# A change to a kernel

A Trainium2 kernel in raw Bass. Each change is traced through the code before it is run; then its result is given, and at the end why.

## The inputs

From the reference program:

~~~python
D_MODEL = 1024
BATCH = 1
SEQ = 256
DEPTH = 2
ATTN_HEAD_DIM = 64
ATTN_HEADS = D_MODEL // 256
ATTN_V_DIM = 2 * ATTN_HEAD_DIM
ATTN_QK_WIDTH = ATTN_HEADS * 2 * ATTN_HEAD_DIM
ATTN_V_WIDTH = ATTN_HEADS * ATTN_V_DIM
Q_BLOCK = 128
ROPE_THETA = 10000.0
SSM_GROUP_CH = 16
SSM_GROUPS = D_MODEL // 32
SSM_WIDTH = SSM_GROUPS * SSM_GROUP_CH
SSM_STATE = 64
SSM_DT_MIN = 1e-3
SSM_DT_MAX = 1e-1
N_BRANCHES = 2
OFF_K = ATTN_QK_WIDTH
OFF_V = OFF_K + ATTN_QK_WIDTH
OFF_U = OFF_V + ATTN_V_WIDTH
OFF_G = OFF_U + SSM_WIDTH
IN_WIDTH = OFF_G + N_BRANCHES * D_MODEL
D_FF = 256 * ((8 * D_MODEL // 3 + 255) // 256)
N_EXPERTS = 8
TOP_K = 2
MOE_BLOCK = 256
RMS_EPS = 1e-6
kernel_name = "hybrid_diffattn_s5_moe_encoder"
_drawn_inputs = setup_inputs
def setup_inputs(seed: int = 0) -> dict:
    key = jax.random.key(seed)
    ks = iter(jax.random.split(key, 40))
    f32 = jnp.float32
    n_dense = (DEPTH + 1) // 2
    n_moe = DEPTH // 2
    def nrm(shape, scale):
        return jax.random.normal(next(ks), shape, f32) * scale
    def gain(shape):
        return 1.0 + nrm(shape, 0.02)
    ssm_p = (DEPTH, 2, SSM_GROUPS, SSM_STATE)
    n_idx = jnp.arange(SSM_STATE, dtype=f32)
    return {
        "x": nrm((BATCH, SEQ, D_MODEL), 1.0),
        "norm_mix": gain((DEPTH, D_MODEL)),
        "w_in": nrm((DEPTH, D_MODEL, IN_WIDTH), D_MODEL ** -0.5),
        "attn_lambda": nrm((DEPTH, 4, ATTN_HEAD_DIM), 0.1),
        "attn_subln": gain((DEPTH, ATTN_V_DIM)),
        "ssm_lam_re": -0.5 + nrm(ssm_p, 0.01),
        "ssm_lam_im": math.pi * n_idx + nrm(ssm_p, 0.01),
        "ssm_log_dt": jax.random.uniform(next(ks), (DEPTH, 2, SSM_GROUPS), f32,
                                         math.log(SSM_DT_MIN), math.log(SSM_DT_MAX)),
        "ssm_b_re": nrm((DEPTH, 2, SSM_GROUPS, SSM_STATE, SSM_GROUP_CH), (2 * SSM_GROUP_CH) ** -0.5),
        "ssm_b_im": nrm((DEPTH, 2, SSM_GROUPS, SSM_STATE, SSM_GROUP_CH), (2 * SSM_GROUP_CH) ** -0.5),
        "ssm_c_re": nrm((DEPTH, 2, SSM_GROUPS, SSM_GROUP_CH, SSM_STATE), (2 * SSM_STATE) ** -0.5),
        "ssm_c_im": nrm((DEPTH, 2, SSM_GROUPS, SSM_GROUP_CH, SSM_STATE), (2 * SSM_STATE) ** -0.5),
        "ssm_d": nrm((DEPTH, SSM_WIDTH), 1.0),
        "w_glu": nrm((DEPTH, SSM_WIDTH, SSM_WIDTH), SSM_WIDTH ** -0.5),
        "w_branch": nrm((DEPTH, N_BRANCHES, ATTN_V_WIDTH, D_MODEL), ATTN_V_WIDTH ** -0.5),
        "w_out": nrm((DEPTH, D_MODEL, D_MODEL), D_MODEL ** -0.5),
        "norm_ffn": gain((DEPTH, D_MODEL)),
        "ffn_w1": nrm((n_dense, D_MODEL, D_FF), D_MODEL ** -0.5),
        "ffn_w3": nrm((n_dense, D_MODEL, D_FF), D_MODEL ** -0.5),
        "ffn_w2": nrm((n_dense, D_FF, D_MODEL), D_FF ** -0.5),
        "moe_router": nrm((n_moe, D_MODEL, N_EXPERTS), D_MODEL ** -0.5),
        "moe_w1": nrm((n_moe, N_EXPERTS, D_MODEL, D_FF), D_MODEL ** -0.5),
        "moe_w3": nrm((n_moe, N_EXPERTS, D_MODEL, D_FF), D_MODEL ** -0.5),
        "moe_w2": nrm((n_moe, N_EXPERTS, D_FF, D_MODEL), D_FF ** -0.5),
        "norm_final": gain((D_MODEL,)),
    }
def setup_inputs(seed=0):
    import zlib
    import numpy as np
    out = dict(_drawn_inputs(seed))
    spreads = {}
    factors = {}
    for name, (base, spread) in spreads.items():
        noise = np.random.default_rng([zlib.crc32(name.encode()), seed]).standard_normal(out[name].shape)
        drawn = base * np.exp(spread * noise) if base else spread * noise
        out[name] = __import__('jax').numpy.asarray(drawn.astype(out[name].dtype))
    for name, factor in factors.items():
        out[name] = (out[name] * factor).astype(out[name].dtype)
    return out
~~~

## The kernel

This version passes the check below. Parts that the changes do not touch are left out, as marked.

~~~python
import math
import concourse.bass as bass
from concourse import mybir
from contextlib import ExitStack
P = 128
SEQ, D = 256, 1024
TH = SEQ // P
KD = D // P
HEADS, HD = 4, 64
WA = HEADS * 2 * HD
NGATE = 2
IN_WIDTH = 4 * WA + NGATE * D
# ... lines 13 to 21 left out
NCH = D_FF // FC
MIX_TILES, FFN_TILES = 25, 3 * NCH
T_FFN0 = MIX_TILES
T_MIX1 = T_FFN0 + FFN_TILES
# ... lines 26 to 32 stand in the diff
W_IN_ORDER = (("u", "v", "q", "k", "g0", "g1", "g2", "g3"),) * 2
LOOP_PROJ = ((0, 1, 2, 3, 4, 5, 6, 7),) * 2
def mixer_turns():
# ... lines 36 to 48 left out
    return {name: n for n, name in enumerate(names)}
TURN = mixer_turns()
AT_ORDER = {name: n for n, name in enumerate(
# ... lines 52 to 55 left out
EC, NEC = 512, 6
# ... lines 57 to 68 left out
STEP_AT = [len(FIRST_TILES) + sum(len(STEPS[i % NEC]) for i in range(c)) for c in range(NEC + 2)]
PJ_PER_LAYER = 15
class Order:
    def __init__(self, eng, sem):
        self.eng, self.sem, self.n, self.turn, self.per = eng, sem, 0, None, 0
    def step(self, ins):
        ins.then_inc(self.sem, 1)
        self.n += 1
        self.eng.wait_ge(self.sem, self.n if self.turn is None else self.turn * self.per + self.n)
    def loop(self, turn, per):
        self.turn, self.per, self.start = turn, per, self.n
# ... lines 80 to 84 left out
def build(nc, x, norm_mix, w_in, attn_lambda, attn_subln, ssm_lam_re, ssm_lam_im, ssm_log_dt, ssm_b_re, ssm_b_im,
          ssm_c_re, ssm_c_im, ssm_d, w_glu, w_branch, w_out, norm_ffn, ffn_w1, ffn_w3, ffn_w2, moe_router,
          moe_w1, moe_w3, moe_w2, norm_final, consts, out):
    f32, f32r, i32, u32 = mybir.dt.float32, mybir.dt.float32r, mybir.dt.int32, mybir.dt.uint32
    ACT, ALU, AX = mybir.ActivationFunctionType, mybir.AluOpType, mybir.AxisListType
    MUL, ADD, SUB = ALU.mult, ALU.add, ALU.subtract
    ctx = ExitStack()
    with ctx:
        def sb(name, shape, dt=f32):
            return ctx.enter_context(nc.sbuf_tensor(name, shape, dt))
        def sem(name):
            return ctx.enter_context(nc.semaphore(name))
        raw = sb("raw", [P, RAWS, TW])
        hi = sb("hi", [P, SPLITS, TW], f32r)
        lo = sb("lo", [P, SPLITS, TW], f32r)
        at_hi = sb("at_hi", [P, KD, SEQ], f32r)
        at_lo = sb("at_lo", [P, KD, SEQ], f32r)
        ht_hi = sb("ht_hi", [P, 2, SEQ], f32r)
        ht_lo = sb("ht_lo", [P, 2, SEQ], f32r)
        xres = sb("xres", [P, TH, D])
        gates = sb("gates", [P, TH, NGATE, D])
        qk = sb("qk", [P, 2, TH, WA])
        vreg = sb("vreg", [P, TH, WA])
        ureg = sb("ureg", [P, TH, WA])
        areg = sb("areg", [P, TH, WA])
        cst = sb("cst", [P, C_END])
        par = sb("par", [P, 7, 64])
        subln = sb("subln", [P, 2, P])
        small = sb("small", [P, 128])
        with nc.sbuf_tensor("php_last", [P, 256], f32) as php_last:
            pass
        gate_store = sb("gate_store", [P, SEQ], f32r)
# ... lines 117 to 124 stand in the diff
        gain = areg[:, :, :].rearrange("p t c -> p (t c)")
        gflat = gates[:, :, :, :].rearrange("p t g d -> p (t g d)")
        ssm = raw[:, 3:RAWS, :].rearrange("p s w -> p (s w)")
# ... lines 128 to 164 left out
        banks = [ctx.enter_context(nc.psum_tensor(f"bank{i}", [P, 512], f32)) for i in range(8)]
        PJ, PY, PV, TR = banks[0:2], banks[2:4], banks[4:6], banks[6:8]
# ... lines 167 to 193 left out
        s_ready, tg_ready, s2_ready, gate_ready, m_ready, x_added = (sem("s_ready"), sem("tg_ready"), sem("s2_ready"),
                                                                     sem("gate_ready"), sem("m_ready"), sem("x_added"))
# ... lines 196 to 200 left out
        sel_ready, pos_full, routed, final_ready, stored = (sem("sel_ready"), sem("pos_full"), sem("routed"),
                                                            sem("final_ready"), sem("stored"))
        gate_exp, router_in, place_ready, pg_full, gt_ready = (sem("gate_exp"), sem("router_in"), sem("place_ready"),
                                                               sem("pg_full"), sem("gt_ready"))
        ye_hi_ready = sem("ye_hi_ready")
        xe_full, xe_hi_ready, xe_lo_ready, ye_ready, comb_full = (sem("xe_full"), sem("xe_hi_ready"), sem("xe_lo_ready"),
                                                                  sem("ye_ready"), sem("comb_full"))
# ... lines 208 to 210 left out
        rows_zero, rows_out, slot_full, slot_ready, xg_in = (sem("rows_zero"), sem("rows_out"), sem("slot_full"),
                                                             sem("slot_ready"), sem("xg_in"))
# ... lines 213 to 247 left out
        u_flat = ureg[:, :, :].rearrange("p t c -> p (t c)")
# ... lines 249 to 299 left out
        r_tab = piece(488, 5)
# ... lines 301 to 304 left out
        place = vreg[:, 1, 0:256].rearrange("p (t s) -> p t s", t=2)
        dskip = small[:, 96:128].rearrange("p (l q) -> p l q", l=2)
        zero_mark = small[:, 92:93]
        root_mark = small[:, 22:23]
        ht_rows_hi = ht_hi[:, :, :].rearrange("p f s -> p (f s)").rearrange("p (f s) -> p f s", s=P)
        ht_rows_lo = ht_lo[:, :, :].rearrange("p f s -> p (f s)").rearrange("p (f s) -> p f s", s=P)
        gate_t = gate_store[:, :].rearrange("p (t c) -> p t c", t=TH)
        dve_mark, power_mark = small[:, 20:21], small[:, 21:22]
        dve_rows, sel_early, inv_ready = sem("dve_rows"), sem("sel_early"), sem("inv_ready")
# ... lines 314 to 319 stand in the diff
                      w1t[:, r1, 4 * m:4 * m + 4, :].unsqueeze(2).broadcast_to([P, 4, 2, 16]),
                      w16t[:, r16, 4 * m:4 * m + 4, :].unsqueeze(3).broadcast_to([P, 4, 2, 16]), MUL)
# ... lines 322 to 324 left out
        def product(tt, own, dst, src, j0, re, im, temps, conj):
# ... lines 326 to 337 left out
            for q0, q1, aps in dst:
                tt(aps[0], t1[:, 0, q0:q1], t2[:, 0, q0:q1], ADD if conj else SUB)
# ... lines 340 to 370 left out
        def place_in_step(c, kind):
            return STEP_AT[c] + [k for k, _ in STEPS[c % NEC]].index(kind)
# ... lines 373 to 384 left out
        def _(sp):
            sp.dma_start(cst[:, C_ID:C_ID + P], consts[:, C_ID:C_ID + P]).then_inc(ident_in, 16)
# ... lines 387 to 432 left out
            def mixer(l):
                t = T_MIX[l]
                for n in (W_IN_COLUMN[name] for name in W_IN_ORDER[l]):
                    for kh in range(2):
                        static_tile(t, lambda s: split_k(s, w_in[l, :, :], 4 * kh, 512 * n, 512))
                        t += 1
                        if t == 2:
                            sp.dma_start(cst[:, C_TRI:C_END], consts[:, C_TRI:C_END]).then_inc(loads, 16)
# ... lines 441 to 459 left out
            with sp.Fori(0, NCH - 1) as c:
                for i, (kind, ahead) in enumerate((("a", 1), ("b", 1), ("c", 0))):
                    slot = raw_slot(T_FFN0 + 2 + i)
                    sp.wait_ge(lo_ready, 3 * c + (T_FFN0 + 2 + i - 2))
                    if kind == "c":
                        dst = raw[:, slot, :].rearrange("p (f c) -> p f c", c=D)
                        for f in range(2):
                            sp.dma_start(dst[:, f, :], f2[bass.ds(c * FC + f * P, P), :]).then_inc(raw_full[slot], 16)
# ... lines 468 to 475 left out
            def expert(turn, here, after):
                for j in range(AHEAD, FFN_TILES + AHEAD):
# ... lines 478 to 482 left out
                    sp.wait_ge(lo_ready, turn * FFN_TILES + (T_MOE + j - RAWS + 1))
# ... lines 484 to 490 left out
            sp.wait_ge(routed, 1)
# ... lines 492 to 506 left out
        def _(pe):
            def mm(o, a, b, start, stop):
                return pe.matmul(o, a, b, start=start, stop=stop)
# ... lines 510 to 524 left out
            def proj(t, l, i, k0, first, last, between=None, rows=None):
                pe.wait_ge(lo_ready, t + 1)
                s = t % SPLITS
                for th in range(TH):
                    if rows is not None:
                        pe.wait_ge(at_lo_ready, at_count(l, rows[0], 2 * th + rows[1]))
                    if first and i == PJ_PER_LAYER - 1:
                        pe.wait_ge(x_added, 8 * l + th + 1)
# ... lines 533 to 764 left out
            def up2(c, a_tile, a_slot, b_tile, b_slot):
# ... lines 766 to 770 left out
                for th in range(TH):
                    if c is None:
                        if th == 1:
                            norm_t(0, "h", 1)
                        pe.wait_ge(x_added, 3 + th)
# ... lines 776 to 841 left out
            mm(bank[:, 16:24], ones, sel[:, 1, :], False, True).then_inc(pos_full, 1)
# ... lines 843 to 849 left out
            def slot_rows(b):
                pe.wait_ge(place_ready, b + 2)
                pe.wait_ge(gt_ready, b + 1)
                for th in range(TH):
                    m = mm(TR[1][:, 0:1], place[:, th, :], cst[:, C_ROW + th:C_ROW + th + 1], th == 0, th == 1)
                m.then_inc(slot_full, 1)
            def rows_t(b):
                pe.wait_ge(xg_in, b * 16 + 16)
                for k in range(KD):
                    m = pe.transpose(banks[4 + k // 4][:, (k % 4) * P:(k % 4 + 1) * P], xg[:, k * P:(k + 1) * P], ident)
                    if k % 4 == 3:
                        m.then_inc(xe_full, 1)
            def up(b, at, bank, half):
                s = (T_MOE + at) % SPLITS
                pe.wait_ge(lo_ready, b * FFN_TILES + (T_MOE + at + 1))
                for k in range(4):
                    m = three(bank[:, :], at_hi[:, 4 * half + k, 0:P], at_lo[:, 4 * half + k, 0:P],
                              hi[:, s, k * 512:(k + 1) * 512], lo[:, s, k * 512:(k + 1) * 512],
                              half == 0 and k == 0, half == 1 and k == 3)
# ... lines 869 to 876 stand in the diff
            def down(b, c, at, kind):
                s = (T_MOE + at) % SPLITS
                pe.wait_ge(lo_ready, b * FFN_TILES + (T_MOE + at + 1))
                pe.wait_ge(ht_lo_ready, b * NEC + (NCH + c + 1))
                if c == NEC:
                    pe.wait_ge(ye_ready, b + 1)
                f0 = 2 if kind == "w2b" else 0
                for f in range(2):
                    for n in range(2):
                        m = three(banks[2 + n][:, :], ht_rows_hi[:, f0 + f, :], ht_rows_lo[:, f0 + f, :],
                                  hi[:, s, f * D + n * 512:f * D + (n + 1) * 512],
                                  lo[:, s, f * D + n * 512:f * D + (n + 1) * 512],
                                  c % NEC == 0 and f0 + f == 0, c == NEC - 1 and f == 1)
                m.then_inc(tile_used, 1)
            def last_down(b):
                s = (T_MOE + FFN_TILES - 1) % SPLITS
                pe.wait_ge(lo_ready, b * FFN_TILES + (T_MOE + FFN_TILES))
                pe.wait_ge(ht_lo_ready, b * NEC + (NCH + NEC))
                for n in range(2):
                    for f in range(2):
                        m = three(banks[2 + n][:, :], ht_rows_hi[:, f, :], ht_rows_lo[:, f, :],
                                  hi[:, s, f * D + n * 512:f * D + (n + 1) * 512],
                                  lo[:, s, f * D + n * 512:f * D + (n + 1) * 512], False, f == 1)
                    m.then_inc(tail_half, 1)
            def last_combine(b):
                pe.wait_ge(gt_ready, b + 1)
                for n in range(2):
                    pe.wait_ge(tail_lo, n + 1)
                    for th in range(TH):
# ... lines 906 to 920 stand in the diff
                    m = mm(TR[1][:, TH * P:TH * P + 1], place[:, th, :], column[:, 1, th:th + 1], th == 0, th == 1)
                m.then_inc(pg_full, 1)
            def expert_step(b, c, final=False):
                for n, (kind, chunk) in enumerate(STEPS[c % NEC]):
                    at = STEP_AT[c] + n
                    if final and kind == "w2":
# ... lines 927 to 934 stand in the diff
                                pe.wait_ge(h_done, b * NEC + (2 * NCH + c + 1))
                                pe.wait_ge(xe_lo_ready, 2 * b + 3)
# ... lines 937 to 940 left out
                        up(b, at, PJ[1] if kind[:2] == "w3" else PJ[0], 0 if kind[-1] == "a" else 1)
                    if n == 0:
                        hidden_t(b, c)
                        if c == 3 and not final:
                            slot_rows(b)
# ... lines 946 to 952 stand in the diff
                pe.wait_ge(xe_lo_ready, half + 1)
                up(0, half, PJ[0], half)
# ... lines 955 to 957 left out
            last = pe.value_load(table[0:1, 0:1], min_val=NE - 1, max_val=MAXB - 1)
# ... lines 959 to 965 left out
        def _(act):
            own = Order(act, act_own)
            def split(t, full_sem, full, src, slot, after=True):
                act.wait_ge(full_sem, full)
                if after:
                    act.wait_ge(tile_used, t - (SPLITS - 1))
                act.activation(hi[:, slot, :], src, ACT.Copy).then_inc(hi_ready, 1)
# ... lines 973 to 978 left out
            def at_part(l, kind, g, k0, kn, c0, scale=1.0):
                bank = wait_turn(act, (l, kind, g))
                act.activation(at_hi[:, k0:k0 + kn, c0:c0 + P], bank[:, 0:kn * P].rearrange("p (k c) -> p k c", k=kn),
                               ACT.Copy, scale=scale).then_inc(at_hi_ready, 1)
            def squares(n, added=None):
                for th in range(TH):
                    if added is not None:
                        act.wait_ge(x_added, added + th + 1)
# ... lines 987 to 997 left out
            def evac(name, dst, bank_cols=512):
                bank = wait_turn(act, name)
                act.activation(dst, bank[:, 0:bank_cols], ACT.Copy).then_inc(tr_free[TURN[name] % 2], 1)
            def from_pj(l, i, tile, dst, func, scale=1.0, view=None):
                for th in range(TH):
# ... lines 1003 to 1008 left out
                    act.activation(dst(th), src, func, scale=factor).then_inc(pj_free[th], 1)
# ... lines 1010 to 1015 left out
            def scale_second(l, j):
                act.wait_ge(factor_ready, 8 * l + j + 1)
                act.activation(second, TR[TURN[(l, "sc", j)] % 2][:, SEQ:2 * SEQ], ACT.Copy, scale=col(C1)).then_inc(second_scaled, 1)
            def weights_back(l, j):
                act.wait_ge(wt_tr, 8 * l + j + 1)
                act.activation(wdiff_t, TR[TURN[(l, "o", j)] % 2][:, 0:2 * P].rearrange("p (t q) -> p t q", t=2),
                               ACT.Copy).then_inc(wt_ready, 1)
# ... lines 1023 to 1044 left out
            def inner_copies(l):
                act.wait_ge(rot_ready, 4 * l + 4)
                for b, bank in enumerate(PY):
                    act.wait_ge(kc_full, 2 * l + b + 1)
                    act.activation(kc[:, 4 * b:4 * b + 4, :], bank[:, 0:448].rearrange("p (q c) -> p q c", q=4),
                                   ACT.Copy).then_inc(kc_ready, 1)
            def scan_tables(l, m):
# ... lines 1052 to 1054 left out
                act.activation(decay[m % 2][:, :, 1:64],
                               par[:, RAD4, 32 * l + 4 * m:32 * l + 4 * m + 4].unsqueeze(2).broadcast_to([P, 4, 63]),
                               ACT.Copy).then_inc(decay_ready, 1)
# ... lines 1058 to 1066 left out
            def mixer(l):
# ... lines 1068 to 1072 left out
                else:
# ... lines 1074 to 1086 left out
                    act.activation(row(R_sh), row(R_red), ACT.Sin, scale=0.5).then_inc(act_par, 1)
# ... lines 1088 to 1119 left out
                for s in range(8):
# ... lines 1121 to 1128 left out
                    if s == 7:
                        act.wait_ge(y_done, DUOS * (l + 1))
                        for half in range(2):
                            act.activation(s4[:, 512 * half:512 * half + 512], PY[half][:, :], ACT.Gelu).then_inc(gelu_ready, 1)
# ... lines 1133 to 1138 left out
                for th in range(TH):
                    act.wait_ge(chan_full, 2 * l + th + 1)
                    act.activation(at_hi[:, 4:8, th * P:(th + 1) * P], PV[th][:, :].rearrange("p (k s) -> p k s", k=4),
                                   ACT.Copy).then_inc(at_hi_ready, 1)
# ... lines 1143 to 1145 left out
                for th in range(TH):
                    act.wait_ge(at_lo_ready, at_count(l, "sa", th))
                    act.activation(s_t[:, :, th * P:(th + 1) * P], PV[th][:, :].rearrange("p (k s) -> p k s", k=4),
                                   ACT.Copy).then_inc(s_ready, 1)
# ... lines 1150 to 1178 left out
                if l == 1:
                    act.wait_ge(router_in, 16)
                    act.activation(router_parts[:, :, 0:NE], router, ACT.Copy).then_inc(router_hi_ready, 1)
# ... lines 1182 to 1185 left out
            def evac_heads(l, kind, th, dst):
                bank = wait_turn(act, (l, kind, th))
                act.activation(dst[:, :, th * P:(th + 1) * P], bank[:, :].rearrange("p (h s) -> p h s", h=HEADS), ACT.Copy,
                               scale=-(HD ** -0.5) if kind == "q" else 1.0).then_inc(tr_free[TURN[(l, kind, th)] % 2], 1)
# ... lines 1190 to 1197 left out
            def silu2(full0, used1):
                for th in range(TH):
                    act.wait_ge(h_full if th == 0 else tile_used, full0 if th == 0 else used1)
                    act.activation(v_flat[:, th * FC:(th + 1) * FC], PJ[th][:, 0:FC], ACT.Silu,
                                   scale=inverse(th)).then_inc(g_ready, 1)
            def hidden_hi(n, cols):
                act.wait_ge(ht_tr, n)
                act.activation(ht_hi[:, :, 0:cols], TR[0][:, 0:2 * cols].rearrange("p (f s) -> p f s", f=2),
                               ACT.Copy).then_inc(ht_hi_ready, 1)
# ... lines 1207 to 1223 left out
            hidden_hi(NCH, SEQ)
# ... lines 1225 to 1228 left out
            def gathered(n):
                for g in range(2):
                    act.wait_ge(xe_full, 2 * n + (g - 1))
                    act.activation(at_hi[:, 4 * g:4 * g + 4, 0:P], banks[4 + g][:, :].rearrange("p (k c) -> p k c", k=4),
                                   ACT.Copy).then_inc(xe_hi_ready, 1)
            def silu(b, c):
                act.wait_ge(tile_used, b * FFN_TILES + (T_MOE + gate_last(c) + 1))
                act.activation(v_flat[:, 0:h_width(c)], PJ[0][:, 0:h_width(c)], ACT.Silu).then_inc(g_ready, 1)
            def hidden_hi_of(b, c):
# ... lines 1238 to 1249 stand in the diff
            def expert_step(b, c, final=False):
# ... lines 1251 to 1257 stand in the diff
                hidden_hi_of(b, c)
# ... lines 1259 to 1265 stand in the diff
                    gathered(b + 2)
                for i in range(at + 4, following + 2):
                    split_to(b, i, final)
# ... lines 1269 to 1275 left out
            act.wait_ge(routed, 1)
            last = act.value_load(table[0:1, 0:1], min_val=NE - 1, max_val=MAXB - 1)
# ... lines 1278 to 1283 left out
            for n in range(2):
                act.wait_ge(tail_half, n + 1)
                act.activation(at_hi[:, 4 * n:4 * n + 4, P:2 * P], PY[n][:, :].rearrange("p (k c) -> p k c", k=4),
                               ACT.Copy, scale=place_gate).then_inc(tail_hi, 1)
            for n in range(2):
                for th in range(TH):
# ... lines 1290 to 1293 left out
                    if n == 1:
                        own.step(m)
                        act.wait_ge(var_ready, 5)
                        act.activation(col(RT + th), col(SS2 + th), ACT.Sqrt, bias=col(VAR + th),
                                       scale=1.0 / D).then_inc(tail_root, 1)
                if n == 0:
                    own.step(m)
                    act.activation(col(VAR, 2), col(SS, 2), ACT.Copy, scale=1.0 / D, bias=EPS).then_inc(var_ready, 1)
            for th in range(TH):
                act.wait_ge(tail_gained, th + 1)
                act.wait_ge(tail_inv, th + 1)
                act.activation(xn[:, th, 0:512], xn[:, th, 0:512], ACT.Copy, scale=inverse(th)).then_inc(left_ready, 1)
        @block.vector
        def _(dve):
            own = Order(dve, dve_own)
            tt, ts, stt = dve.tensor_tensor, dve.tensor_scalar, dve.scalar_tensor_tensor
            def split(t, slot, src):
                dve.wait_ge(hi_ready, t + 1)
                tt(lo[:, slot, :], src, hi[:, slot, :].bitcast(f32), SUB).then_inc(lo_ready, 1)
# ... lines 1313 to 1316 left out
            def at_part(l, kind, g, k0, kn, c0, scale=None):
# ... lines 1318 to 1321 left out
                if scale is None:
                    tt(dst, src, first, SUB).then_inc(at_lo_ready, 1)
                else:
                    stt(dst, src, scale, first, MUL, SUB).then_inc(at_lo_ready, 1)
            def gained(stage, n, th):
# ... lines 1327 to 1331 left out
                tt(xn[:, th, half], xres[:, th, half], PV[n][:, :] if stage == 0 else gain[:, half], MUL).then_inc(xn_ready, 1)
            def inverses(stage):
# ... lines 1334 to 1336 left out
                ts(col(VAR, 2), col(SS, 2), 1.0 / D, EPS, MUL, ADD).then_inc(var_ready, 1)
# ... lines 1338 to 1340 left out
                ts(col(RH, 2), col(RI, 2), 0.5, None, MUL).then_inc(inv_ready, 1)
# ... lines 1342 to 1426 left out
            def weights(l, j):
# ... lines 1428 to 1430 left out
                stt(wdiff, TR[TURN[(l, "sc", j)] % 2][:, 0:SEQ], col(RR), second, MUL, ADD).then_inc(w_ready, 1)
            def gated(l, i, tile, g, n):
                for th in range(TH):
# ... lines 1434 to 1438 left out
                    stt(z, z, 1.0, PJ[th][:, :], ADD, MUL).then_inc(pj_free[th], 1)
# ... lines 1440 to 1443 left out
            def add_out(l, i, tile, n):
                for th in range(TH):
# ... lines 1446 to 1450 left out
                    tt(z, z, PJ[th][:, :], ADD).then_inc(x_added, 1)
                    dve.wait_ge(x_added, 8 * l + 2 * n + th + 1)
                    gained(2 * l + 1, n, th)
            def mixer(l):
# ... lines 1455 to 1518 left out
                for h in range(TH):
                    half = slice(h * P, (h + 1) * P)
                    dve.wait_ge(at_hi_ready, at_count(l, "sa", h))
                    tt(at_lo[:, 4:8, half], PV[h][:, :].rearrange("p (k s) -> p k s", k=4),
                       at_hi[:, 4:8, half].bitcast(f32), SUB).then_inc(at_lo_ready, 1)
                wait_read(dve, (l, "o", 6))
                wait_read(dve, (l, "o", 7))
                ts(col(AV, 8), col(AS, 8), 1.0 / P, EPS, MUL, ADD).then_inc(avar_ready, 1)
# ... lines 1527 to 1564 left out
                if l == 1:
                    dve.wait_ge(router_hi_ready, 1)
                    tt(router_parts[:, :, NE:2 * NE], router, router_parts[:, :, 0:NE].bitcast(f32), SUB).then_inc(router_ready, 1)
# ... lines 1568 to 1570 left out
            def add_ffn(n, th):
                dve.wait_ge(y_half if n == 0 else tile_used, 1 if n == 0 else T_MIX1)
                z = xres[:, th, n * 512:(n + 1) * 512]
                tt(z, z, banks[2 + 2 * th + n][:, :], ADD).then_inc(x_added, 1)
                dve.wait_ge(x_added, 4 + 2 * n + th + 1)
# ... lines 1576 to 1599 left out
            ts(row(R_red), row(R_red), 3.1415925, -3.1415925, ALU.min, ALU.max).then_inc(dve_rows, 1)
# ... lines 1601 to 1639 left out
            def hidden_lo(n, cols):
                dve.wait_ge(ht_hi_ready, n)
                tt(ht_lo[:, :, 0:cols], TR[0][:, 0:2 * cols].rearrange("p (f s) -> p f s", f=2),
                   ht_hi[:, :, 0:cols].bitcast(f32), SUB).then_inc(ht_lo_ready, 1)
# ... lines 1644 to 1650 left out
            hidden_lo(1, SEQ)
            with dve.Fori(1, NCH - 1) as c:
# ... lines 1653 to 1656 left out
                hidden_lo(c + 1, SEQ)
            hidden2(2 * NCH - 1, NCH - 1, False)
            split_static(T_MIX1 - 1)
            split_static(T_MIX1)
            hidden_lo(NCH, SEQ)
            split_static(T_MIX1 + 1)
# ... lines 1663 to 1668 stand in the diff
            own.step(dve.tensor_copy(r_tmp, sums[:, :, 0, :]))
            own.step(tt(r_logit, r_tmp, sums[:, :, 1, :], ADD))
            for th in range(TH):
                own.step(dve.max(r_best[:, th, :], r_logit[:, th, :]))
                own.step(dve.max_index(r_index[:, th, :], r_best[:, th, :], r_logit[:, th, :]))
            own.step(tt(r_diff, r_best[:, :, 1], r_best[:, :, 0], SUB))
            tt(r_diff, r_diff, col(RI, 2), MUL).then_inc(sel_early, 1)
            own.step(dve.tensor_copy(r_indexf, r_index[:, :, 0:2]))
            experts_row = cst[:, C_IOTA:C_IOTA + NE]
            own.step(tt(r_hot, experts_row.unsqueeze(1).unsqueeze(1).broadcast_to([P, 2, 2, NE]),
                        r_indexf.rearrange("p t i -> p i t").unsqueeze(3).broadcast_to([P, 2, 2, NE]), ALU.is_equal))
# ... lines 1680 to 1683 left out
            own.step(ts(r_g, r_exp, 1.0, None, ADD))
            own.step(dve.reciprocal(r_g, r_g))
            own.step(tt(r_exp, r_exp, r_g, MUL))
            for i, g in enumerate((r_g, r_exp)):
# ... lines 1688 to 1699 left out
            def gathered(n):
                for g in range(2):
                    dve.wait_ge(xe_hi_ready, 2 * n + (g - 1))
                    tt(at_lo[:, 4 * g:4 * g + 4, 0:P], banks[4 + g][:, :].rearrange("p (k c) -> p k c", k=4),
                       at_hi[:, 4 * g:4 * g + 4, 0:P].bitcast(f32), SUB).then_inc(xe_lo_ready, 1)
            own.step(dve.tensor_copy(column, cols[:, :, :, 0]))
            places().then_inc(place_ready, 1)
            own.step(dve.tensor_tensor_scan(r_rank, cst[:, C_ONE:C_ONE + NE], r_over, 0.0, MUL, ADD))
            own.step(tt(x_one, r_rank.unsqueeze(1).broadcast_to([P, 3, NE]),
                        cst[:, C_IOTA + 1:C_IOTA + 4].unsqueeze(2).broadcast_to([P, 3, NE]), ALU.is_equal))
            ts(r_pos, cols[:, 0, :, 0:NE], 1000.0 - P, None, ADD)
            own.step(tt(x_one, x_one, r_over.unsqueeze(1).broadcast_to([P, 3, NE]), MUL))
            own.step(tt(x_name, x_one, experts_row.unsqueeze(1).broadcast_to([P, 3, NE]), MUL))
            own.step(dve.tensor_reduce(r_tab[:, 2:5], x_name, AX.X, ADD))
            for i, values in enumerate((r_pos, cols[:, 1, :, 0:NE])):
                own.step(tt(x_tmp, values.unsqueeze(2).broadcast_to([P, 2, 3, NE]),
                            x_one.unsqueeze(1).broadcast_to([P, 2, 3, NE]), MUL))
                own.step(dve.tensor_reduce(cols[:, i, :, NE:MAXB], x_tmp, AX.X, ADD))
# ... lines 1718 to 1724 stand in the diff
                if h_width(c) == EC:
                    dve.wait_ge(tile_used, b * FFN_TILES + (T_MOE + up_last(c) + 1))
                right = PJ[1][:, 0:EC] if h_width(c) == EC else PJ[0][:, FC:2 * FC]
                tt(v_flat[:, 0:h_width(c)], v_flat[:, 0:h_width(c)], right, MUL).then_inc(h_done, 1)
            def hidden_lo_of(b, c):
# ... lines 1730 to 1747 stand in the diff
            def expert_step(b, c, final=False):
                at, following = STEP_AT[c], STEP_AT[c + 1]
                if c != NEC - 1:
                    hidden(b, c)
# ... lines 1752 to 1764 stand in the diff
                    dve.wait_ge(slot_full, b + 1)
                    ts(slot_row[:, :], TR[1][:, 0:1], -1.0, float(SEQ), MUL, ADD).then_inc(slot_ready, 1)
                if c == NEC - 2:
                    hidden(b, c + 1)
                if c == NEC - 2 and not final:
# ... lines 1770 to 1784 stand in the diff
            for c in range(1, NEC):
                expert_step(last, c, True)
            for n in range(2):
# ... lines 1788 to 1793 stand in the diff
                dve.wait_ge(tail_comb, i + 1)
                tt(z, z, bank[:, :], ADD).then_inc(tail_added, 1)
            dve.wait_ge(gain_in, 80)
            for th in range(TH):
# ... lines 1798 to 1801 left out
                stt(xn[:, th, 512:1024], xres[:, th, 512:1024], col(RI + th), gain[:, 512:1024], MUL, MUL).then_inc(final_ready, 1)
        @block.gpsimd
        def _(pool):
            own = Order(pool, pool_own)
            tt = pool.tensor_tensor
            def load_matrices(l):
                for r, src in enumerate((ssm_b_re, ssm_b_im)):
# ... lines 1809 to 1821 left out
            def mark(signal):
                pool.memset(zero_mark, 0.0).then_inc(signal, 1)
# ... lines 1824 to 1893 left out
            pool.wait_ge(rows_zero, 1)
            pool.dma_start(xn_rows[SEQ:SEQ + 1, :], zero_row).then_inc(rows_out, 16)
# ... lines 1896 to 1912 stand in the diff
                tt(xn[:, th, 0:512], xres[:, th, 0:512], gain[:, 0:512], MUL).then_inc(tail_gained, 1)
_INS = ["x", "norm_mix", "w_in", "attn_lambda", "attn_subln", "ssm_lam_re", "ssm_lam_im", "ssm_log_dt", "ssm_b_re",
        "ssm_b_im", "ssm_c_re", "ssm_c_im", "ssm_d", "w_glu", "w_branch", "w_out", "norm_ffn", "ffn_w1", "ffn_w3",
        "ffn_w2", "moe_router", "moe_w1", "moe_w3", "moe_w2", "norm_final"]
def shape_constants():
    import numpy as np
    c = np.zeros((P, C_END), np.float32)
    c[:, C_ID:C_ID + P] = np.eye(P)
    c[:, C_TRI:C_TRI + P] = np.triu(np.ones((P, P)), 1)
    c[:, C_ONE:C_ONE + P] = 1.0
    c[:, C_IOTA:C_IOTA + P] = np.arange(P)
    for i in range(4):
# ... lines 1925 to 1930 stand in the diff
    pos = (4 * (np.arange(P)[:, None] % 64) + 2 * (np.arange(P)[:, None] // 64) + np.arange(TH)).astype(np.float32)
    ang = (pos[:, :, None] * freq).astype(np.float32).astype(np.float64)
    c[:, C_COS:C_COS + P] = np.concatenate([np.cos(ang), np.cos(ang)], -1).reshape(P, P)
    c[:, C_SIN:C_SIN + P] = np.concatenate([-np.sin(ang), np.sin(ang)], -1).reshape(P, P)
    return c
def kernel(**inputs):
# ... lines 1937 to 1942 left out
    for name in _INS + ["consts"]:
        a = shape_constants() if name == "consts" else _np.ascontiguousarray(inputs[name])
        arrays[f"in_{name}_dram"] = a
        args.append(nc.dram_tensor(f"in_{name}_dram", a.shape, _mybir.dt.from_np(a.dtype), kind="ExternalInput").ap())
    args.append(nc.dram_tensor("out_0_dram", (1, SEQ, D), _mybir.dt.float32, kind="ExternalOutput").ap())
# ... lines 1948 to 1950 left out
~~~

## The check

Each version is built for the chip and then run in the instruction-level simulator with its race detector on. The run must end, and the outputs must be finite and agree with the reference within bounds. A version can fail by a data race, a semaphore race, a deadlock, NaN or inf, wrong values, a read of memory that it has not written, or a refusal by the build. The simulator fills memory that was never written with NaN and refuses most reads of bytes that still belong to an earlier tile. The race detector takes semaphore waits and drains, with what follows from them, as order. Queue order serves between TensorE's matmuls and transposes, except in the row-tile case below; on another engine it does not order a compute instruction's write after an earlier compute instruction's read, whatever the distance. It also counts as data races, when nothing orders them, two engines on one PSUM bank and 32-partition quadrant, reads included; two matmuls from different row tiles of one tiling mode into one bank and quadrant; and two Pool instructions in which different Q7 cores both read or both write the same 16 partitions, the cores being counted from each operand's start partition. A wait on an engine's compute instruction covers its earlier compute instructions. Most reads of SBUF or PSUM bytes last written under another tensor's name are refused, padding included.

## Change 1, to the kernel above

~~~diff
--- before.py
+++ after.py
@@ -26,7 +26,7 @@
 T_MOE = T_MIX1 + MIX_TILES
 T_MIX = (0, T_MIX1)
 C_ID, C_TRI, C_ONE, C_IOTA, C_SEL, C_COS, C_SIN = 0, 128, 256, 384, 512, 640, 768
-C_ROW, C_END = 896, 898
+C_ROW, C_SLOT, C_END = 896, 898, 899
 GROUPS = (0, 2, 1, 3)
 B_TURNS = (6, 7, 0, 1, 2, 3, 4, 5)
 W_IN_COLUMN = {"q": 0, "k": 1, "v": 2, "u": 3, "g0": 4, "g1": 5, "g2": 6, "g3": 7}
@@ -117,8 +117,11 @@
         sum_ready, y_half, xn_scaled, whole_inv = sem("sum_ready"), sem("y_half"), sem("xn_scaled"), sem("whole_inv")
         factor_ready, second_scaled = sem("factor_ready"), sem("second_scaled")
         half_scores = sem("half_scores")
-        table = sb("table", [P, 5], i32)
+        table = sb("table", [P, 6], i32)
         slot_row = sb("slot_row", [P, 1], i32)
+        token_row = table[:, 5:6]
+        moe_sum = nc.dram_tensor("moe_sum", (SEQ + P, D), f32, kind="Internal").ap()
+        y_out, back_in = sem("y_out"), sem("back_in")
         xn_rows = nc.dram_tensor("xn_rows", (SEQ + 1, D), f32, kind="Internal").ap()
         ident = cst[:, C_ID:C_ID + P]
         xn = qk[:, :, :, :].rearrange("p a t c -> p (a t c)").rearrange("p (t d) -> p t d", t=TH)
@@ -314,6 +317,10 @@
         BC_LOADS = 16 * 12
         KC_LOADS = 16 * 16
         place_gate = small[:, 93:94]
+        numbers = small[:, 74:80].rearrange("p (k t) -> p k t", t=TH)
+        row_tmp = small[:, 80:81]
+        y_rows = u_flat
+        Y_START = 16 * 3
         comb_banks = (TR[0], TR[1], PV[0], PV[1])
         def phase_product(tt, dst, m, r1, r16):
             return tt(dst.rearrange("p (j a c) -> p j a c", j=4, a=2),
@@ -869,8 +876,6 @@
                 m.then_inc(tile_used, 1)
             def hidden_t(b, c):
                 pe.wait_ge(h_done, b * NEC + (2 * NCH + c + 1))
-                if c == 1:
-                    pe.wait_ge(x_added, b * 4 + 9)
                 for f in range(h_width(c) // P):
                     m = pe.transpose(TR[0][:, f * P:(f + 1) * P], v_flat[:, f * P:(f + 1) * P], ident)
                 m.then_inc(ht_tr, 1)
@@ -906,15 +911,11 @@
                         bank = comb_banks[2 * n + th]
                         mm(bank[:, :], gate_t[:, th, :], at_hi[:, 4 * n:4 * n + 4, P:2 * P], True, False)
                         mm(bank[:, :], gate_t[:, th, :], at_lo[:, 4 * n:4 * n + 4, P:2 * P], False, True).then_inc(tail_comb, 1)
-            def combine(b):
-                pe.wait_ge(gt_ready, b + 1)
-                pe.wait_ge(ye_ready, b + 1)
-                for i, bank in enumerate(comb_banks):
-                    n, th = i // 2, i % 2
-                    mm(bank[:, :], gate_t[:, th, :], at_hi[:, 4 * n:4 * n + 4, P:2 * P], True, False)
-                    mm(bank[:, :], gate_t[:, th, :], at_lo[:, 4 * n:4 * n + 4, P:2 * P], False, True).then_inc(comb_full, 1)
+            def place_numbers(b):
+                for th in range(TH):
+                    m = mm(TR[1][:, 0:3], place[:, th, :], numbers[:, :, th], th == 0, th == 1)
+                m.then_inc(pg_full, 1)
             def place_t(b):
-                pe.wait_ge(x_added, b * 4 + 12)
                 for th in range(TH):
                     pe.transpose(TR[1][:, th * P:(th + 1) * P], place[:, th, :], ident)
                 for th in range(TH):
@@ -927,8 +928,6 @@
                         last_down(b)
                     elif kind[:2] == "w2":
                         down(b, c, at, kind)
-                        if c == NEC and kind == "w2a":
-                            combine(b)
                     elif not (final and chunk == NEC):
                         if kind in ("w1a", "ka"):
                             if c == NEC - 1:
@@ -946,7 +945,10 @@
                         if c == 4 and not final:
                             rows_t(b)
                 if c == 1:
-                    place_t(b)
+                    if final:
+                        place_t(b)
+                    else:
+                        place_numbers(b)
             pe.wait_ge(place_ready, 1)
             gather()
             for half in range(2):
@@ -1238,12 +1240,12 @@
                 act.wait_ge(ht_tr, b * NEC + (NCH + c + 1))
                 act.activation(ht_rows_hi[:, 0:h_width(c) // P, :], TR[0][:, 0:h_width(c)].rearrange("p (f s) -> p f s", s=P),
                                ACT.Copy).then_inc(ht_hi_ready, 1)
-            def result_hi(b, used):
+            def result(b, used):
                 act.wait_ge(tile_used, used)
+                act.wait_ge(gt_ready, b + 1)
                 for n in range(2):
-                    m = act.activation(at_hi[:, 4 * n:4 * n + 4, P:2 * P], PY[n][:, :].rearrange("p (k c) -> p k c", k=4),
-                                       ACT.Copy, scale=place_gate)
-                m.then_inc(ye_hi_ready, 1)
+                    m = act.activation(y_rows[:, n * 512:(n + 1) * 512], PY[n][:, :], ACT.Copy, scale=place_gate)
+                m.then_inc(ye_ready, 1)
             def split_to(b, at, final):
                 if not (final and at >= FFN_TILES):
                     split_moe(b, at)
@@ -1251,7 +1253,7 @@
                 at, following = STEP_AT[c], STEP_AT[c + 1]
                 if not (final and c == NEC - 1):
                     split_to(b, at + 2, final)
-                if c == 2:
+                if c == 2 and final:
                     act.wait_ge(pg_full, b + 1)
                     act.activation(gate_t, TR[1][:, 0:SEQ].rearrange("p (t c) -> p t c", t=TH), ACT.Copy)
                     act.activation(place_gate, TR[1][:, SEQ:SEQ + 1], ACT.Copy).then_inc(gt_ready, 1)
@@ -1259,7 +1261,7 @@
                 if final and c == NEC - 1:
                     return
                 if c == NEC:
-                    result_hi(b, b * FFN_TILES + (T_MOE + place_in_step(c - 1, "w2") + 1))
+                    result(b, b * FFN_TILES + (T_MOE + place_in_step(c - 1, "w2") + 1))
                 split_to(b, at + 3, final)
                 silu(b, c + 1)
                 if c == NEC - 2 and not final:
@@ -1663,6 +1665,8 @@
             mixer(1)
             for th in range(TH):
                 ts(xn[:, th, :], xn[:, th, :], col(RI + th), None, MUL).then_inc(xn_scaled, 1)
+            ts(numbers[:, 1, :], cst[:, C_ROW:C_ROW + TH], -1.0, float(SEQ), MUL, ADD)
+            dve.memset(numbers[:, 2, :], 1.0)
             dve.wait_ge(logits_full, 1)
             bank = PY[0]
             sums = bank[:, 0:32].rearrange("p (t i e) -> p t i e", t=2, i=2)
@@ -1718,7 +1722,7 @@
             own.step(ts(cols[:, 0, :, NE:MAXB], cols[:, 0, :, NE:MAXB], -1000.0, None, ADD))
             own.step(dve.memset(r_tab[:, 1:2], float(NE - 1)))
             own.step(ts(r_tab[:, 0:1], r_rank[:, NE - 1:NE], float(NE - 1), None, ADD))
-            dve.tensor_copy(table[:, :], r_tab).then_inc(routed, 1)
+            dve.tensor_copy(table[:, 0:5], r_tab).then_inc(routed, 1)
             gathered(1)
             def hidden(b, c):
                 dve.wait_ge(g_ready, b * NEC + (2 * NCH + c + 1))
@@ -1730,18 +1734,12 @@
                 dve.wait_ge(ht_hi_ready, b * NEC + (NCH + c + 1))
                 tt(ht_rows_lo[:, 0:h_width(c) // P, :], TR[0][:, 0:h_width(c)].rearrange("p (f s) -> p f s", s=P),
                    ht_rows_hi[:, 0:h_width(c) // P, :].bitcast(f32), SUB).then_inc(ht_lo_ready, 1)
-            def result_lo(b):
-                dve.wait_ge(ye_hi_ready, b + 1)
-                for n in range(2):
-                    m = stt(at_lo[:, 4 * n:4 * n + 4, P:2 * P], PY[n][:, :].rearrange("p (k c) -> p k c", k=4), place_gate,
-                            at_hi[:, 4 * n:4 * n + 4, P:2 * P].bitcast(f32), MUL, SUB)
-                m.then_inc(ye_ready, 1)
-            def add_block(b):
-                for i, bank in enumerate(comb_banks):
-                    n, th = i // 2, i % 2
-                    z = xres[:, th, n * 512:(n + 1) * 512]
-                    dve.wait_ge(comb_full, b * 4 + (i + 1))
-                    tt(z, z, bank[:, :], ADD).then_inc(x_added, 1)
+            def numbers_of(b):
+                dve.wait_ge(pg_full, b + 1)
+                dve.wait_ge(y_out, b * 16 + Y_START)
+                dve.tensor_copy(place_gate, TR[1][:, 0:1])
+                own.step(stt(row_tmp, TR[1][:, 2:3], 0.0, cst[:, C_SLOT:C_SLOT + 1], ALU.is_equal, MUL))
+                tt(token_row[:, :], TR[1][:, 1:2], row_tmp, ADD).then_inc(gt_ready, 1)
             def split_to(b, at, final):
                 if not (final and at >= FFN_TILES):
                     split_moe(b, at)
@@ -1752,13 +1750,11 @@
                 if not (final and c == NEC - 1):
                     split_to(b, at + 2, final)
                 hidden_lo_of(b, c)
-                if c == NEC:
-                    result_lo(b)
                 if final and c == NEC - 1:
                     return
                 split_to(b, at + 3, final)
                 if c == 2 and not final:
-                    dve.wait_ge(gt_ready, b + 1)
+                    numbers_of(b)
                     own.step(dve.tensor_copy(column, cols[:, :, :, bass.ds(b + 1, 1)].rearrange("p a t o -> p a (t o)")))
                     places().then_inc(place_ready, 1)
                 if c == 3 and not final:
@@ -1770,15 +1766,13 @@
                     gathered(b + 2)
                 for i in range(at + 4, following + 2):
                     split_to(b, i, final)
-                    if c == NEC and i == at + 5:
-                        add_block(b)
             for j in range(2, 6):
                 split_moe(0, j)
             expert_step(0, 0)
             dve.wait_ge(routed, 1)
             last = dve.value_load(table[0:1, 0:1], min_val=NE - 1, max_val=MAXB - 1)
             with dve.Fori(0, last) as b:
-                own.loop(b, 1)
+                own.loop(b, 2)
                 for c in range(1, NEC + 1):
                     expert_step(b, c)
                 own.end()
@@ -1788,6 +1782,7 @@
                 dve.wait_ge(tail_hi, n + 1)
                 stt(at_lo[:, 4 * n:4 * n + 4, P:2 * P], PY[n][:, :].rearrange("p (k c) -> p k c", k=4), place_gate,
                     at_hi[:, 4 * n:4 * n + 4, P:2 * P].bitcast(f32), MUL, SUB).then_inc(tail_lo, 1)
+            dve.wait_ge(back_in, 16 * TH)
             for i, bank in enumerate(comb_banks):
                 n, th = i // 2, i % 2
                 z = xres[:, th, n * 512:(n + 1) * 512]
@@ -1896,17 +1891,38 @@
             for th in range(TH):
                 pool.wait_ge(xn_scaled, th + 1)
                 pool.dma_start(xn_rows[th * P:(th + 1) * P, :], xn[:, th, :]).then_inc(rows_out, 16)
+            pool.wait_ge(x_added, 12)
+            for i, th in enumerate((0, 1, 0)):
+                pool.dma_start(moe_sum[i * P:(i + 1) * P, :], xres[:, th, :]).then_inc(y_out, 16)
             pool.wait_ge(routed, 1)
             last = pool.value_load(table[0:1, 0:1], min_val=NE - 1, max_val=MAXB - 1)
             def rows_in_order():
                 pool.indirect_dma_start(xg, None, xn_rows[:, :],
                                         bass.IndirectOffsetOnAxis(ap=slot_row[:, 0:1], axis=0)).then_inc(xg_in, 16)
+            def rows_added():
+                pool.indirect_dma_start(moe_sum[:, :], bass.IndirectOffsetOnAxis(ap=token_row[:, 0:1], axis=0), y_rows, None,
+                                        compute_op=ADD).then_inc(y_out, 16)
+            def after():
+                tt(zero_mark, zero_mark, zero_mark, MUL)
             pool.wait_ge(rows_out, 16 * (TH + 1))
             pool.wait_ge(slot_ready, 1)
+            rows_in_order()
+            pool.wait_ge(y_out, Y_START)
             with pool.Fori(0, last - 1) as b:
+                pool.wait_ge(ye_ready, b + 1)
+                after()
+                rows_added()
+                pool.wait_ge(slot_ready, b + 2)
+                after()
                 rows_in_order()
-                pool.wait_ge(slot_ready, b + 2)
-            rows_in_order()
+                pool.wait_ge(y_out, b * 16 + (Y_START + 16))
+            pool.wait_ge(ye_ready, last)
+            after()
+            rows_added()
+            pool.wait_ge(y_out, last * 16 + Y_START)
+            after()
+            for th in range(TH):
+                pool.dma_start(xres[:, th, :], moe_sum[th * P:(th + 1) * P, :]).then_inc(back_in, 16)
             pool.wait_ge(gain_in, 80)
             for th in range(TH):
                 pool.wait_ge(tail_added, th + 1)
@@ -1925,6 +1941,7 @@
         for g in range(2):
             for h in range(GC):
                 c[64 * g + GC * i + h, C_SEL + 32 * i + GC * g + h] = 1.0
+    c[:, C_SLOT] = SEQ + np.arange(P)
     c[:, C_ROW:C_ROW + TH] = SEQ - P * np.arange(TH) - np.arange(P)[:, None]
     half = HD // 2
     freq = (1.0 / (np.float32(10000.0) ** (np.arange(half, dtype=np.float32) / np.float32(half)))).astype(np.float32)
~~~

### Trace

1. Hunks in order.
 - Constants: `C_SLOT = 898`, `C_END = 899`; `cst` grows by one column.
 - `table` becomes `[P, 6]` and `token_row` is its column 5. New: DRAM `moe_sum` of 384 rows, and semaphores `y_out`, `back_in`.
 - `numbers = small[:, 74:80]`, `row_tmp = small[:, 80:81]`, `y_rows = u_flat`, `Y_START = 48`.
 - PE: `hidden_t` and `place_t` lose their `x_added` waits. `combine` goes. `place_numbers` writes `TR[1][:, 0:3]`; `place_t` runs only in the final block.
 - ACT: `result` writes `y_rows` and increments `ye_ready`; the gate copies run only in the final block.
 - DVE: `numbers` is initialised; the `table` copy is limited to 0:5; `result_lo` and `add_block` go; `numbers_of` comes; `own.loop(b, 2)`; tail wait on `back_in` 32.
 - Pool: `moe_sum` is filled; `rows_added`, `after`, new loop waits, and `xres` reloaded.
 - Host: `c[:, C_SLOT] = SEQ + np.arange(P)`.

2. Are the numbers right? `C_ROW` holds 256 - 128t - p, so `-1.0 * C_ROW + SEQ` gives 128t + p, the token index. `numbers[:, 2, :]` is 1. The matmul `place.T @ numbers` gives per slot [gate, token, filled]. An empty slot gives [0, 0, 0], so `row_tmp` is 256 + p and `token_row` is 256..383, inside 384 rows. A filled slot has `row_tmp` = 0 and a token in 0..255. A block serves one expert, so no token repeats in it; dummy rows differ by p. The DMA page's warning on repeated scatter indices is met.

3. Who writes `numbers[:, 0, :]`, columns 74:76? Only k = 1 and 2 are written by name. The final path takes the gate from `column[:, 1, th:th+1]`. If `column` is `small[:, 72:76]`, its second half is exactly 74:76. That definition is left out. The layout fits it, but printed lines do not settle it. The same holds for whether `small[:, 76:81]` and `u_flat` are otherwise free.

4. Operands. `stt(row_tmp, TR[1][:, 2:3], 0.0, cst[...])` has one PSUM tensor; `tt(token_row, TR[1][:, 1:2], row_tmp, ADD)` also has one. Both write SBUF. The accumulating DMA is issued by `pool`, as the Trainium skill's DMA page requires. No DMA touches PSUM. The matmul writes 3 fp32 columns of one bank. `cst` column 898 arrives with the `C_TRI:C_END` load and is filled on the host.

5. `y_out` counts. Three fills give 48. Pool waits 48 before any add. Add b brings 64 + 16b. Trip b = 0: DVE waits 48. Trip 3: DVE waits 96, which is 48 + 3 adds. Add 3 needs `ye_ready` 4, which needs `gt_ready` 4 from that same `numbers_of(3)`, so it cannot fill the count early. After the loop Pool waits 16·last + 48, all `last` adds. Each add waits for the previous one, so the read-modify-write warning is respected.

6. Pool counts, last = 7. One gather before the loop, then b = 0..5 give six: 7 gathers for `rows_t(0..6)`. Adds: 6 in the loop and one after, 7 for blocks 0..6. The final block 7 goes through `last_combine`. No block is missed or doubled.

7. Deadlock? Trip b: Pool waits `ye_ready` b+1, adds b, then waits `slot_ready` b+2. That needs `slot_rows(b+1)`, which needs `gt_ready` b+2, which needs `y_out` 64 + 16b, which is add b, already issued. ACT `result(b)` waits `gt_ready` b+1, given at c = 2 while it runs at c = 6. `place_numbers(b)` closes c = 1, before DVE's c = 2. No cycle.

8. Write after read on `y_rows`, `place_gate`, `token_row`. `numbers_of(b)` waits for add b-1, and that add followed `ye_ready` b, so ACT has finished reading `place_gate`. ACT rewrites `y_rows` only after `gt_ready` b+1, hence after add b-1 read it. `own.step` orders `row_tmp` before its reader. The two steps per trip match `own.loop(b, 2)`: the one in `numbers_of` and the `column` copy.

9. Two writers of `gt_ready`: DVE gives 1..7, ACT gives 8 in the final block after `pg_full` 8. `place_t(7)` follows PE's earlier `gt_ready` 7 wait in `slot_rows(6)`, so the increments are ordered. `pg_full` stays on PE.

10. `TR[1]` without the `x_added` wait. `place_numbers(b)` overwrites what DVE read for `slot_row` of b-1. PE's `rows_t(b-1)` at c = 4 waited `xg_in` 16b, from a gather issued after `slot_ready` b, the increment of that read. Closed. `slot_rows(b)` waits `gt_ready` b+1, after DVE's reads of `TR[1]`. `place` is rewritten only after DVE's `pg_full` wait. For the final `place_t` the same `xg_in` wait holds.

11. `TR[0]` and PV. The combine that used them is gone inside the loop, so the removed `hidden_t` wait protected only that. Hidden transposes follow a `down` that waited `ht_lo_ready`. PV is written by `rows_t(b)`, whose gather follows `slot_ready` b+1; DVE ran `gathered(b+1)` before that. In PY, inside the loop, ACT is the only reader and PE waits `ye_ready` b+1 before restarting.

12. Is `place_gate` in the final block safe, now that ACT writes what ACT read? `result(6)` increments `ye_ready` 7, PE's `down` waits for it, then `place_t` gives `pg_full` 8 and ACT waits for that. Closed by semaphores, DVE's last write included through `gt_ready` 7.

13. `xres`. Pool waits `x_added` 12, the last residual add (4 + 4 + 4). The fills only read. The reload follows `y_out` 160, far behind all readers. DVE waits `back_in` 32 before adding the last block. `moe_sum` rows 256..383 are filled from half 0, so no unwritten bytes are accumulated.

14. `after()` does `tt(zero_mark, zero_mark, zero_mark, MUL)` repeatedly on Pool. Is the next write ordered after the earlier read? Pool queue order does not count. Between neighbours lies a DMA issued behind the first one, whose completion is waited on directly (`y_out`) or through PE (`xg_in`). If a wait on a Pool-issued instruction covers Pool's earlier ones, this closes. All start at partition 0, so each Q7 core keeps its own 16 partitions. The value stays 0. It rests on the DMA's completion covering the earlier Pool operation, so some doubt remains.

15. Weighing. Counts, indices, bank reuse and the accumulate chain close. Open are the unseen homes of `column`, of `small[:, 76:81]` and of other users of `u_flat`, plus the repeated `zero_mark` operation; a failure there would most likely be a data race. The riskiest new access is the accumulate into `moe_sum`, closed by `pool.wait_ge(y_out, b * 16 + (Y_START + 16))`. The forecast is a pass.

Verdict before the run: it passes the check (chance of passing: 69 in 100).

### Result

The version failed with a data race.

~~~text
RaceCondition: Single-core race (core 0)
READ(small) without proper synchronization with prior op WRITE(small) which is Pool instruction #425, but this READ is only synchronized with Pool instructions through #417.
Prior Instruction I-9478 :  PL TensorTensor wait:S[ye_ready]>=R[Pool_tmp_9475] out=[dt.float32@small_set+92:[[128, 128], [1, 1]]] in=[dt.float32@small_set+92:[[128, 128], [1, 1]], dt.float32@small_set+92:[[128, 128], [1, 1]]] op=AluOpType.mult 
Current Instruction I-9485 :  PL TensorTensor wait:S[slot_ready]>=R[Pool_tmp_9482] out=[dt.float32@small_set+92:[[128, 128], [1, 1]]] in=[dt.float32@small_set+92:[[128, 128], [1, 1]], dt.float32@small_set+92:[[128, 128], [1, 1]]] op=AluOpType.mult 
~~~

## Trying a fix

Both instructions are calls of `after()` on Pool. I-9478, which waits on `ye_ready`, writes `zero_mark` (`small` column 92) as Pool instruction #425. I-9485, which waits on `slot_ready` in the same trip, reads that column while synchronized only through #417. Between them stands `rows_added()`. DVE's `slot_ready` follows its wait on `y_out`, but that counts the DMA's completion, and the message shows that this does not cover the earlier `tt`. Step 14 assumed that it did. The change's `tt(zero_mark, zero_mark, zero_mark, MUL)` set the fault off. A repair must make each call wait for the previous call's own increment, also across trips and after the loop. Doing this in `after()` covers all four calls. `ye_hi_ready` has no printed user left, so its place can serve.

~~~diff
--- before.py
+++ after.py
@@ -206,5 +206,5 @@
         gate_exp, router_in, place_ready, pg_full, gt_ready = (sem("gate_exp"), sem("router_in"), sem("place_ready"),
                                                                sem("pg_full"), sem("gt_ready"))
-        ye_hi_ready = sem("ye_hi_ready")
+        after_done = sem("after_done")
         xe_full, xe_hi_ready, xe_lo_ready, ye_ready, comb_full = (sem("xe_full"), sem("xe_hi_ready"), sem("xe_lo_ready"),
                                                                   sem("ye_ready"), sem("comb_full"))
@@ -1903,6 +1903,7 @@
                 pool.indirect_dma_start(moe_sum[:, :], bass.IndirectOffsetOnAxis(ap=token_row[:, 0:1], axis=0), y_rows, None,
                                         compute_op=ADD).then_inc(y_out, 16)
-            def after():
-                tt(zero_mark, zero_mark, zero_mark, MUL)
+            def after(earlier):
+                pool.wait_ge(after_done, earlier)
+                tt(zero_mark, zero_mark, zero_mark, MUL).then_inc(after_done, 1)
             pool.wait_ge(rows_out, 16 * (TH + 1))
             pool.wait_ge(slot_ready, 1)
@@ -1911,15 +1912,15 @@
             with pool.Fori(0, last - 1) as b:
                 pool.wait_ge(ye_ready, b + 1)
-                after()
+                after(b * 2)
                 rows_added()
                 pool.wait_ge(slot_ready, b + 2)
-                after()
+                after(b * 2 + 1)
                 rows_in_order()
                 pool.wait_ge(y_out, b * 16 + (Y_START + 16))
             pool.wait_ge(ye_ready, last)
-            after()
+            after(last * 2 - 2)
             rows_added()
             pool.wait_ge(y_out, last * 16 + Y_START)
-            after()
+            after(last * 2 - 1)
             for th in range(TH):
                 pool.dma_start(xres[:, th, :], moe_sum[th * P:(th + 1) * P, :]).then_inc(back_in, 16)
~~~

Before each call the count equals the calls already made: 2b and 2b + 1 in trip b, then 2·last - 2 and 2·last - 1 after `last - 1` trips. Each wait names only earlier Pool instructions, so no deadlock arises, and it orders both the read and the rewrite of `zero_mark`. The number of semaphores stays the same. A left-out user of `ye_hi_ready` would stop the build. The larger risk is a second race hidden behind this one, in `u_flat` or `small`. Chance of passing: 73 in 100.

The patched version ran through, but was refused by a rule of the check.

~~~text
negative_wait: it waits on a semaphore against a negative constant, or a register that may be negative, for which a chip waits for ever: leave such a wait out: ['Pool_tmp_9507', 'Pool_tmp_9519']
~~~

### A second try, on top of the first

The first try's cause held and its race is gone: the version ran through, with no race, deadlock or wrong value named. Its patch fell short in the form of its waits. The refusal names two registers that may be negative, and the patch has exactly two waits with a subtraction: `after(last * 2 - 2)` and `after(last * 2 - 1)`. The registers are likely these, as the loop's `b * 2` and `b * 2 + 1` start at 0 and 1 and only grow. With `last` at least `NE - 1` = 7 the values are 12 or more, but the rule evidently does not credit that bound. A repair can count the same calls without subtracting. Two increments before the loop raise every count by two, to `b * 2 + 2`, `b * 2 + 3`, `last * 2` and `last * 2 + 1`. `mark(after_done)` supplies the first and `after(1)` the second. A wait on `ye_ready` 1 in front, which trip 0 makes anyway, keeps the order that the first `zero_mark` access had.

~~~diff
--- before.py
+++ after.py
@@ -1910,17 +1910,20 @@
             rows_in_order()
             pool.wait_ge(y_out, Y_START)
+            pool.wait_ge(ye_ready, 1)
+            mark(after_done)
+            after(1)
             with pool.Fori(0, last - 1) as b:
                 pool.wait_ge(ye_ready, b + 1)
-                after(b * 2)
+                after(b * 2 + 2)
                 rows_added()
                 pool.wait_ge(slot_ready, b + 2)
-                after(b * 2 + 1)
+                after(b * 2 + 3)
                 rows_in_order()
                 pool.wait_ge(y_out, b * 16 + (Y_START + 16))
             pool.wait_ge(ye_ready, last)
-            after(last * 2 - 2)
+            after(last * 2)
             rows_added()
             pool.wait_ge(y_out, last * 16 + Y_START)
-            after(last * 2 - 1)
+            after(last * 2 + 1)
             for th in range(TH):
                 pool.dma_start(xres[:, th, :], moe_sum[th * P:(th + 1) * P, :]).then_inc(back_in, 16)
~~~

The loop adds 2·(last - 1) to the two early increments, so the first call after it finds 2·last and the second 2·last + 1; every wait names calls already made. No constant is subtracted, so no register can be taken as negative. The early wait on `ye_ready` 1 needs only the first gather and the fills, which are already issued, so it cannot deadlock. The small risk is that the named registers belong to other waits. Chance of passing: 90 in 100.

The patched version passed the check.

The pass confirms that the race is gone and that the new counts meet. It bears out that the two subtracting waits were the refused ones, though the second patch changed the counts of all four calls; no hunk was run alone and no chip run was made. That `mark(after_done)` comes after the earlier uses of `zero_mark` rests on left-out lines and on the pass. The patch cures the fault with real waits and gives up nothing of the change. Its early wait on `ye_ready` 1 repeats that of trip 0. "needs only the first gather and the fills" is true of Pool's own work alone: ACT, DVE, PE and the weight tiles must also advance.

## Why change 1 failed

The deciding rule comes from the message and the check: a Pool read after a Pool write needs a wait or a drain that covers the writer, and the completion of a DMA issued later is not one. Before the change the Pool loop held only gathers and waits, with no compute instruction to order.

The first patch met a second rule, about its own waits: the check refuses a wait whose register may be negative, whatever value it takes in the run.

A chip would very likely be unharmed by the race (not run). The Trainium skill's GPSIMD page names the stale read where a different core wrote the partitions; here all operands start at partition 0. Zero times zero also stays zero, and no printed line uses the product.

The trace in hindsight. Step 14 found the right pair and closed it wrongly: "Between neighbours lies a DMA issued behind the first one, whose completion is waited on directly (`y_out`) or through PE (`xg_in`)." The step itself noted that it rested on this, then left it as doubt.

The printed loop showed the gap: the `tt` increments no semaphore, so no wait names it. The direct `y_out` wait in the loop also comes after the second `after()`, not between the pair; only the indirect path through DVE lies there.

Step 15 listed the `zero_mark` operation among the open points and chose the accumulate as the riskiest new access. The counts of steps 5, 6 and 13, seven gathers, seven adds and `y_out` 160 for `last` = 7, recount correctly. The patched version shows no second fault in the change.

To carry over. When a Pool compute instruction is added that reads or rewrites bytes which an earlier one wrote, or rewrites bytes which an earlier one read, look between the two for a wait on the increment of the earlier one or of a later Pool compute instruction, or for a drain; the completion of a DMA issued behind it does not count for this checker. The first try's "must make each call wait for the previous call's own increment" is therefore one way and not the only one.
